# A change to a kernel

A Trainium2 kernel in raw Bass. Each change is traced through the code before it is run; then its result is given, and at the end why.

## The inputs

From the reference program:

~~~python
D_MODEL = 1024
BATCH = 1
SEQ = 512
DEPTH = 1
DEC_BATCH = 8
DEC_SEQ = 1
PAST_LEN = 2048
PAGE_SIZE = 128
HEAD_DIM = 64
N_HEADS = D_MODEL // HEAD_DIM
N_KV = 4
HPG = N_HEADS // N_KV
CMP_STRIDE = 16
CMP_BLOCK = 2 * CMP_STRIDE
CMP_HIDDEN = HEAD_DIM
SEL_BLOCK = 64
N_SELECT = 16
WINDOW = 512
Q_BLOCK = 128
S5_WIDTH = D_MODEL // 2
S5_CH = 16
S5_GROUPS = S5_WIDTH // S5_CH
S5_STATE = 64
D_FF = 4 * D_MODEL
D_Q = N_HEADS * HEAD_DIM
D_KV = N_KV * HEAD_DIM
D_IN = D_Q + 6 * D_KV + 3 * N_HEADS + S5_WIDTH + 2 * D_MODEL
SPLITS = [D_Q, D_Q + 6 * D_KV, D_Q + 6 * D_KV + 3 * N_HEADS, D_Q + 6 * D_KV + 3 * N_HEADS + S5_WIDTH]
EPS = 1e-6
NEG = -1e30
FORCE = 1e4
WIN_CACHE = min(WINDOW, PAST_LEN)
N_PAGES = PAST_LEN // PAGE_SIZE
N_PHYS = DEC_BATCH * N_PAGES + max(1, (DEC_BATCH * N_PAGES) // 4)
kernel_name = 'nsa_s5_gated_hybrid_step'
~~~

The reference program's inputs, by name, type and shape:

~~~text
x_prompt: float32 [1, 512, 1024]
x_sample: float32 [8, 1, 1024]
cache_kv_cmp: float32 [160, 128, 2, 4, 64]
cache_kv_slc: float32 [160, 128, 2, 4, 64]
state_kv_win: float32 [8, 512, 2, 4, 64]
state_s5: float32 [8, 32, 64, 2]
page_table: int32 [8, 16]
norm_mix_pre: float32 [1024]
norm_mix_post: float32 [1024]
norm_mlp_pre: float32 [1024]
norm_mlp_post: float32 [1024]
w_in: float32 [1024, 5168]
cmp_pe_k: float32 [32, 64]
cmp_w1_k: float32 [32, 64, 64]
cmp_w2_k: float32 [64, 64]
cmp_pe_v: float32 [32, 64]
cmp_w1_v: float32 [32, 64, 64]
cmp_w2_v: float32 [64, 64]
s5_a_re: float32 [32, 64]
s5_a_im: float32 [32, 64]
s5_log_dt: float32 [32]
s5_b_re: float32 [32, 64, 16]
s5_b_im: float32 [32, 64, 16]
s5_c_re: float32 [32, 16, 64]
s5_c_im: float32 [32, 16, 64]
s5_d: float32 [512]
s5_w_glu: float32 [512, 512]
s5_b_glu: float32 [512]
w_branch_nsa: float32 [1024, 1024]
w_branch_s5: float32 [512, 1024]
w_out: float32 [1024, 1024]
w_mlp_up: float32 [1024, 4096]
w_mlp_down: float32 [4096, 1024]
~~~

## The kernel

This version passes the check below. Parts that the changes do not touch are left out, as marked.

~~~python
from contextlib import ExitStack
import numpy as np
import concourse.bass as bass
from concourse import mybir
ALU = mybir.AluOpType
ACT = mybir.ActivationFunctionType
AX = mybir.AxisListType.X
F32 = mybir.dt.float32
BF16 = mybir.dt.bfloat16
I32 = mybir.dt.int32
P = 128
D = 1024
KD = D // P
T = 512
TT = T // P
NB = 8
NT = T + NB
# ... lines 18 to 21 left out
NG, HPG, DH = 4, 4, 64
# ... lines 23 to 36 left out
NCOL = NK + NB
# ... lines 38 to 51 left out
NS = 3
CO_ID = 0
# ... lines 54 to 98 left out
W_OUT, W_UP = 16, 20
SU += [(kind, c, x) for kind, c in MLP_SEQ for x in range(4)]
W_END = len(SU) - 4
# ... lines 102 to 163 left out
def build(nc, a):
    with ExitStack() as ctx:
        def sb(name, shape, dt=F32):
            return ctx.enter_context(nc.sbuf_tensor(name, shape, dt))
        def sem(name):
            return ctx.enter_context(nc.semaphore(name))
# ... lines 170 to 174 left out
        QO = sb("QO", [P, 2 * KD * NT])
        KVU = sb("KVU", [P, 12 * NT])
        kvs = sb("kvs", [NB, 3 * KVW])
        R = sb("R", [P, 17920])
# ... lines 179 to 185 left out
        ident = consts[:, CO_ID:CO_ID + P]
# ... lines 187 to 191 left out
        gT = tiny(2 * KD).rearrange("p (w k) -> p w k", w=2)
# ... lines 193 to 200 left out
        ssq, rstd = tiny(5), tiny(5)
        epsb = tiny(1)
# ... lines 203 to 214 left out
        pmx = tiny(4)
        PS = ctx.enter_context(nc.psum_tensor("PS", [P, 8, 512], F32))
# ... lines 217 to 240 left out
        yg_ready = sem("yg_ready")
        ssq_ready = sem("ssq_ready")
# ... lines 243 to 257 left out
        ends_full = sem("ends_full")
        ends_free = sem("ends_free")
# ... lines 260 to 266 stand in the diff
        keys_pool = [sem(f"keys_pool{i}") for i in range(7)]
        kt_ready = sem("kt_ready")
        qm_zero = sem("qm_zero")
        qm_ready = sem("qm_ready")
# ... lines 271 to 277 stand in the diff
        w1_in = sem("w1_in")
        xt_full = sem("xt_full")
# ... lines 280 to 320 left out
        tu_ready = sem("tu_ready")
        tm_ready = sem("tm_ready")
# ... lines 323 to 328 stand in the diff
        ws_ready = sem("ws_ready")
        pr_full = sem("pr_full")
        pr_copied = sem("pr_copied")
        pr_added = sem("pr_added")
        mid_ready = sem("mid_ready")
        sum_ready = sem("sum_ready")
        yt_full = sem("yt_full")
        yt_sq = sem("yt_sq")
# ... lines 337 to 360 left out
        UC = QO[:, KD * NT:KD * NT + NST * UCW].rearrange("p (i k) -> p i k", i=NST)
        KPS = QO[:, 6464:6976].rearrange("p (i c) -> p i c", i=NST)
        DI = QO[:, 6976:7488].rearrange("p (i c) -> p i c", i=NST)
        I4 = QO[:, 7488:7520]
        STS = QO[:, 4160:4416].rearrange("p (c r) -> p c r", r=2)
        STP = QO[0:NST, 4416:4672].rearrange("p (c r) -> p c r", r=2)
        nat = QO[0:NST, 3120:3504].rearrange("p (k c) -> p k c", k=3)
        ldt2 = QO[0:NST, 3504:3506]
        gnat = QO[0:2 * KD, 3520:3648]
# ... lines 370 to 376 stand in the diff
        EXT = (PS[:, 6, :], KVU[:, 1040:1552])
        BAS = KVU[:, 4 * NT:4 * NT + 2048].rearrange("p (r i t) -> p r i t", r=2, i=NST)
        st0 = KVU[:, 0:256]
        zst = QO[:, 6224:6224 + 2 * NT].rearrange("p (s t) -> p s t", s=2)
        kst = QO[:, 7264:8288].rearrange("p (s t c) -> p s t c", s=2, t=TT)
# ... lines 382 to 387 left out
        XT = QO[:, 6224:8272].rearrange("p (s c) -> p s c", s=4)
# ... lines 389 to 398 left out
        SA = QO[:, 4160:6209]
        SAT = SA[:, 0:2048].rearrange("p (x a t) -> p a x t", a=4, t=32)
        SW = R[:, 13921:14434]
# ... lines 402 to 413 left out
        PTA = R[:, 1536:4096].rearrange("p (g c) -> p g c", c=P)
# ... lines 415 to 423 left out
        PTPC = [R[:, c:c + 512].rearrange("p (g c) -> p g c", g=NG) for c in (14784, 15296, 15808, 1024)]
        PCF = [R[:, c:c + 512].rearrange("p (h n) -> p h n", n=32) for c in (15968, 16796, 17308, 3072)]
        PCP = [x[:, :, 0:NCP] for x in PCF]
        sgl = R[:, 0:4 * NT].rearrange("p (k t) -> p k t", t=NT)
        RES = [KVU[:, 2 * NT * j:2 * NT * j + 2 * NT].rearrange("p (s t) -> p s t", s=2) for j in range(4)]
        mT = R[:, 14 * NT:22 * NT].rearrange("p (k t) -> p k t", t=NT)
        zo = R[:, 0:8 * NT].rearrange("p (k t) -> p k t", t=NT)
        TO = R[:, 4160:7280].rearrange("p (i k t) -> p i k t", i=3, k=4)
# ... lines 432 to 438 stand in the diff
        TF = R[:, 8320:11440].rearrange("p (i k t) -> p i k t", i=3, k=4)
        TH = R[:, 11440:14560].rearrange("p (i k t) -> p i k t", i=3, k=4)
        WSB = [R[:, 14560:16608], QO[:, 0:2048], QO[:, 5 * D:7 * D]]
        CXB = [[R[:, c:c + HALF] for c in (16608, 16868, 17128, 17388)],
               [QO[:, c:c + HALF] for c in (2048, 2308, 2568, 2828)],
               [R[:, c:c + HALF] for c in (4160, 4420, 4680, 4940)],
               [KVU[:, c:c + HALF] for c in (4160, 4420, 4680, 5760)]]
        def weight_sums(w):
            ws = WSB[0 if w % 2 == 0 else 1 if w < W_OUT else 2].rearrange("p (i k c) -> p i k c", i=4, k=4)
            return [ws[:, j, 0:2] if SU[w][0] == "s5" else ws[:, j] for j in range(4)]
        def unit_work(w):
            return CXB[0 if w % 2 == 0 else 1 if w < W_OUT else 2 if w < W_UP else 3]
        yacc = KVU[:, 0:KD * NT].rearrange("p (k t) -> p k t", t=NT)
        ytp = R[:, 0:TT * D].rearrange("p (t d) -> p t d", d=D)
        yts = R[0:NB, 8320:8320 + D]
        def unit_blocks(w):
            kind, c, x = SU[w]
            lo, hi = slice(0, HALF), slice(HALF, NT)
            if w < W_OUT:
                dst = RES[("ga", "gb", "na", "s5").index(kind)]
                return dst[:, 0, lo], dst[:, 0, hi], dst[:, 1, lo], dst[:, 1, hi]
            dst = zo if kind == "out" else F[:, c % 2] if kind == "up" else yacc
            return dst[:, 2 * x, lo], dst[:, 2 * x, hi], dst[:, 2 * x + 1, lo], dst[:, 2 * x + 1, hi]
        YT_AFTER = {W_OUT + 1: (0, (0, 1)), W_OUT + 2: (0, (2, 3)), W_OUT + 3: (0, (6, 7)),
                    W_END + 1: (1, (0, 1)), W_END + 2: (1, (2, 3)), W_END + 3: (1, (6, 7))}
        YT_INSIDE = {W_OUT + 3: (0, (4, 5)), W_END + 3: (1, (4, 5))}
        NONE = (0, ())
        YT_BASE = (W_OUT, W_END)
        def yt_tiles(table, w):
            g, tiles = table.get(w, NONE)
            return [(g, m) for m in tiles]
# ... lines 470 to 528 left out
        CW = [(0, NB, 0, kind) for kind in range(2)]
# ... lines 530 to 551 left out
        def scale_probs(eng, n, i, x, j, c0):
# ... lines 553 to 555 left out
            S = PP[:, n % 2, j, c0:c0 + P * (t + 1)]
# ... lines 557 to 566 left out
        def _(sp):
            sp.dma_start(consts[:, 0:P], a["consts"][:, 0:P]).then_inc(consts_in, 16)
            for t in range(TT):
                sp.dma_start(xtm[:, t, :], a["x_prompt"][0, P * t:P * t + P, :]).then_inc(x_in[t], 16)
            sp.dma_start(xtm[0:NB, TT, :], a["x_sample"].rearrange("b o d -> (b o) d")).then_inc(x_in[TT], 16)
# ... lines 572 to 607 left out
            for n, (kind, arg, count, _) in enumerate(PLAN):
# ... lines 609 to 612 left out
                S = slab(n)
                done = slab_in[n % NS]
                if kind == "win":
                    c0, w = arg
                    sp.dma_start(S[:, 0:KD * w].rearrange("p (k c) -> p k c", c=w),
                                 wq[:, :, c0:c0 + w]).then_inc(done, 16)
# ... lines 619 to 630 left out
                elif kind == "q":
                    dst = S.rearrange("p (k h j d) -> p k h j d", k=KD, h=HPG, j=2)
                    for j in range(2):
                        for h in range(HPG):
                            c0 = ((2 * arg[0] + j) * HPG + h) * DH
                            sp.dma_start(dst[:, :, h, j, :], wq[:, :, c0:c0 + DH]).then_inc(done, 16)
                    if n == 1:
                        state_load()
                elif kind == "cmp":
                    for s_ in kv_store:
                        sp.wait_ge(s_, 16)
                    for q in range(4):
                        sp.dma_start(S[32 * q:32 * q + 32, 0:2048], a["kv_cmp_prompt"].rearrange(
                            "o (n q s) k g d -> q (o n) (s k g d)", q=4, s=4)[q]).then_inc(done, 16)
                    key_loads(14, 15)
                elif kind == "winrows":
                    kv, bh = arg
                    dst = S.rearrange("p (b g c) -> p b g c", b=4, g=4)
                    for b4 in range(4):
                        src = a["state_kv_win"][4 * bh + b4 if kv else 2 * b4 + bh].rearrange("(g t) k x d -> t k g (x d)", t=P)[:, kv]
                        sp.dma_start(dst[:, b4], src).then_inc(done, 16)
                elif kind == "vpage":
                    dst = S.rearrange("p (x c) -> p x c", x=16)
                    for x in range(16):
                        at = slab_page(arg, x)
                        v = sp.value_load(pages[0:1, at:at + 1], min_val=0, max_val=N_PHYS - 1)
                        sp.dma_start(dst[:, x, :], slc[bass.DynSlice(v, 1)].rearrange("o t c -> (o t) c")
                                     [:, 256:512]).then_inc(done, 16)
                elif kind == "glu":
                    sp.dma_start(S[:, 0:2048].rearrange("p (k c) -> p k c", k=4),
                                 a["s5_w_glu"].rearrange("(k p) c -> p k c", p=P)).then_inc(done, 16)
                elif kind == "gate":
                    dst = S.rearrange("p (w k c) -> p w k c", w=2, c=2 * P)
                    for w in range(2):
                        c0 = C_GM + w * D + 2 * P * arg[0]
                        sp.dma_start(dst[:, w], wq[:, :, c0:c0 + 2 * P]).then_inc(done, 16)
                elif kind == "branch":
                    c0 = 2 * P * arg[0]
                    dst = S[:, 0:2048].rearrange("p (k c) -> p k c", c=2 * P)
                    wn = a["w_branch_nsa"].rearrange("(q j h d) c -> q j d h c", q=2, j=2, h=HPG)
                    for q in range(2):
                        for j in range(2):
                            sp.dma_start(dst[64 * j:64 * j + 64, 4 * q:4 * q + 4, :],
                                         wn[q, j][:, :, c0:c0 + 2 * P]).then_inc(done, 16)
                    sp.dma_start(S[:, 2048:3072].rearrange("p (k c) -> p k c", c=2 * P),
                                 a["w_branch_s5"].rearrange("(k p) c -> p k c", p=P)[:, :, c0:c0 + 2 * P]
                                 ).then_inc(done, 16)
                elif kind == "out":
                    sp.dma_start(S.rearrange("p (k c) -> p k c", c=512),
                                 a["w_out"].rearrange("(k p) c -> p k c", p=P)[:, :, 512 * arg[0]:512 * arg[0] + 512]
                                 ).then_inc(done, 16)
                elif kind == "up":
                    sp.dma_start(S.rearrange("p (k c) -> p k c", c=512),
                                 a["w_mlp_up"].rearrange("(k p) c -> p k c", p=P)
                                 [:, :, D * arg[0] + 512 * arg[1]:D * arg[0] + 512 * arg[1] + 512]).then_inc(done, 16)
                elif kind == "down":
                    sp.dma_start(S.rearrange("p (k c) -> p k c", c=512),
                                 a["w_mlp_down"].rearrange("(k p) c -> p k c", p=P)
                                 [:, KD * arg[0]:KD * arg[0] + KD, 512 * arg[1]:512 * arg[1] + 512]).then_inc(done, 16)
        ROWS = [P] * TT + [NB]
# ... lines 691 to 693 left out
        def _(pool):
            n_ch = [0]
            def link(ins):
                n_ch[0] += 1
                ins.then_inc(pool_ch, 1)
                pool.wait_ge(pool_ch, n_ch[0])
# ... lines 700 to 756 left out
            for n, (kind, arg, _, count) in enumerate(PLAN):
# ... lines 758 to 760 left out
                b, half = arg
                for c in range(2):
                    pool.indirect_dma_start(
                        slab(n)[:, 2048 * c:2048 * c + 2048], None, cmp_rows, bass.IndirectOffsetOnAxis(
                            ap=row_cmp[:, 4 * b + 2 * half + c:4 * b + 2 * half + c + 1], axis=0)).then_inc(rows_in[n % NS], 16)
# ... lines 766 to 776 left out
                ins.then_inc(as_p, 1)
            pool.dma_start(a["kv_win_sample"][:, 0:WIN - 1].rearrange("b t k g d -> b (t k g d)"),
# ... lines 779 to 787 stand in the diff
                    G(C12, u2, p5, ALU.add).then_inc(mid_ready, 1)
                    pool.wait_ge(pr_added, 5 * w + 3)
                    G(C22, u3, p5, ALU.add).then_inc(sum_ready, 1)
                    continue
                pool.wait_ge(pr_added, 5 * w - 5)
                G(C11, C11, q1, ALU.add)
                G(C22, C22, p5, ALU.add)
                pool.wait_ge(pr_added, 5 * w + 1)
                link(G(C12, C12, p5, ALU.add))
                G(C12, C12, u2, ALU.add).then_inc(mid_ready, 1)
# ... lines 798 to 803 stand in the diff
            n_ch = [0]
            def link(ins):
                n_ch[0] += 1
                ins.then_inc(act_ch, 1)
                act.wait_ge(act_ch, n_ch[0])
            def root(c0, c1, rows):
                return nc.scalar.activation(ssq[0:rows, c0:c1], ssq[0:rows, c0:c1], ACT.Sqrt, scale=1.0 / D,
                                            bias=epsb[0:rows, :])
            def rms(src, junk_, ready):
                for t, r in enumerate(ROWS):
                    ready(t)
                    link(nc.scalar.activation(junk_[0:r, :], src[0:r, t, :], ACT.Square,
                                              accum_out=ssq[0:r, t:t + 1]))
                    root(t, t + 1, r).then_inc(root_ready, 1)
            for k, name in enumerate(("s5_a_re", "s5_a_im")):
                act.dma_start(nat[:, k, :], a[name].rearrange("(i g) n -> i (g n)", g=2)).then_inc(par_in, 16)
            act.dma_start(ldt2, a["s5_log_dt"].rearrange("(i g) -> i g", g=2)).then_inc(par_in, 16)
            for w, name in enumerate(("norm_mix_pre", "norm_mlp_pre")):
                act.dma_start(gnat[KD * w:KD * w + KD, :], a[name].rearrange("(k p) -> k p", p=P)).then_inc(gains_in, 16)
            act.wait_ge(par_in, 16 * N_PAR)
            nc.scalar.activation(nat[:, 2, :].rearrange("p (g n) -> p g n", g=2),
                                 ldt2.unsqueeze(2).to_broadcast([NST, 2, N5]), ACT.Copy).then_inc(nat_ready, 1)
# ... lines 826 to 828 left out
            rms(xtm, junk, lambda t: act.wait_ge(x_in[t], 16))
# ... lines 830 to 832 left out
            nc.scalar.activation(sh, ang2, ACT.Sin, scale=0.5).then_inc(trig_ready, 1)
            for r, name in enumerate(("s5_c_re", "s5_c_im")):
# ... lines 835 to 837 left out
            def chunk_copies(ii):
# ... lines 839 to 845 left out
                nc.scalar.activation(UC[96:128, ii::4, NB + NK:UCW], uT[rows, :, T:NT],
                                     ACT.Copy).then_inc(chunks_ready, 1)
# ... lines 848 to 857 left out
            for u, unit in enumerate(UNITS):
# ... lines 859 to 861 left out
                if kind == "gemm" and unit[4][0] != "gn":
                    to = unit[4]
                    scale = 1.0
                    if to[0] == "u":
                        dst = uT[:, to[1], :]
                    elif to[0] == "q":
                        dst = qT[:, to[1], :]
                        scale = DH ** -0.5
                    elif to[1] > 0 and to[2] < 2:
                        act.wait_ge(kt_ready, 2)
                        dst = kT[:, 2 * (to[1] - 1) + to[2], :]
                    else:
                        dst = zst[:, to[2] % 2, :]
# ... lines 875 to 879 left out
                elif kind == "tr":
# ... lines 881 to 883 left out
                    if c > 0 and m >= 2:
                        dst = vtm[:, :, 256 * (c - 1) + P * (m - 2):256 * (c - 1) + P * (m - 1)]
                    else:
                        dst = kst[:, nkv % 2]
                    nc.scalar.activation(kvs[:, KVW * c + P * m:KVW * c + P * m + P], pr[0:NB, 1, 0:P], ACT.Copy)
                    nc.scalar.activation(dst, pr[:, 0, :].rearrange("p (t c) -> p t c", t=TT),
                                         ACT.Copy).then_inc(pair_free, 1)
# ... lines 891 to 893 left out
                    act.dma_start(out, dst).then_inc(kv_store[nkv % 4], 16)
# ... lines 895 to 904 left out
                elif kind == "ct":
# ... lines 906 to 908 left out
                    src = pr[:, 0, :].rearrange("p (i g c) -> p g i c", g=2, c=C5)
                    for g in range(2):
                        rows = slice(64 * g, 64 * g + 64)
                        nc.scalar.activation(C0P[rows, r, :, 16 * g:16 * g + 16], src[rows, g], ACT.Copy,
                                             scale=-1.0 if r else 1.0)
# ... lines 914 to 916 left out
                elif kind == "y":
                    ii = unit[1]
                    rows = slice(32 * ii, 32 * ii + 32)
                    src = pr[:, :, 0:2 * NCOL].rearrange("p h (m k) -> p h m k", m=2)
# ... lines 921 to 956 left out
            def xt_evac(r, w):
# ... lines 958 to 961 left out
                nc.scalar.activation(XT[:, r % 4, 0:w], PS[:, bank, 0:w], ACT.Copy).then_inc(xt_ready, 1)
# ... lines 963 to 985 left out
            for v in range(10):
# ... lines 987 to 995 left out
                if v < 9:
                    dst = PTPC[v] if v < 4 else PTA[:, 4 * v - 16:4 * v - 12, :]
# ... lines 998 to 1003 left out
            for n in range(NTK + 3):
                if 2 <= n <= NTK + 1:
# ... lines 1006 to 1010 left out
                    nc.scalar.activation(blocks(m, PTP[:, m % 2, 0, :], P * (t + 1)),
                                         blocks(m, PS[:, 5, :], P * (t + 1)), ACT.Copy).then_inc(at_a, 1)
# ... lines 1013 to 1020 left out
                if n >= 3 and TASKS[n - 3][3] == 1:
                    act.wait_ge(ao_full, n - 2)
                    nx = TASKS[n - 3][4]
                    nc.scalar.activation(out_block(n - 3), PS[:, 7, 0:P * nx].rearrange("p (x c) -> p x c", x=nx),
                                         ACT.Copy).then_inc(ao_free, 1)
# ... lines 1026 to 1031 left out
            def gates(w):
                if 0 <= w < W_OUT and SU[w][0] in ("ga", "gb"):
                    act.wait_ge(pr_added, 5 * w + 5)
# ... lines 1035 to 1044 stand in the diff
                        nc.scalar.activation(sqj[:, t, :], bank_of("t", g, m)[:, P * t:P * t + P], ACT.Square,
                                             accum_out=sqm[:, t, m:m + 1])
                    nc.scalar.activation(sqj[0:NB, TT, :], bank_of("s", g, m)[0:NB, 0:P], ACT.Square,
                                         accum_out=sqm[0:NB, TT, m:m + 1]).then_inc(yt_sq, 1)
            for w in range(len(SU)):
                q1, p5 = unit_work(w)[0:2]
                if w >= 2:
                    act.wait_ge(pr_added, 5 * (w - 1))
                    act.wait_ge(sum_ready, w - 1)
                for i, to in ((1, q1), (2, p5)):
                    act.wait_ge(pr_full, 7 * w + i)
                    nc.scalar.activation(to, product_of(w, i), ACT.Copy).then_inc(pr_copied, 1)
                gates(w - 1)
                if w == W_OUT:
                    act.wait_ge(pr_added, 5 * W_OUT)
                    act.wait_ge(sum_ready, W_OUT)
                    act.dma_start(x1[:, 0:TT, :], a["x_prompt"].rearrange("o (t p) d -> p (o t) d", p=P)
                                  ).then_inc(x2_in, 16)
# ... lines 1063 to 1081 stand in the diff
                    act.dma_start(a["y_sample"].rearrange("b o d -> (b o) d"), x1[0:NB, TT, :]).then_inc(stores, 16)
            act.wait_ge(stores, 16 * 8)
        @block.vector
        def _(dve):
            n_ch = [0]
            def link(ins):
                n_ch[0] += 1
                ins.then_inc(dve_ch, 1)
# ... lines 1090 to 1096 stand in the diff
                        w = ROWS[t]
                        dve.wait_ge(xnt_full, v + 1)
                        V.tensor_tensor(hT[:, 4 * half:4 * half + 4, P * t:P * t + w],
                                        PS[:, 4 + v % 4, 0:4 * w].rearrange("p (k c) -> p k c", k=4),
                                        gains[:, 4 * half:4 * half + 4].unsqueeze(2).to_broadcast([P, 4, w]),
                                        ALU.mult).then_inc(xnt_free, 1)
# ... lines 1103 to 1115 stand in the diff
                evac(4)
            dve.wait_ge(par_full, 1)
            V.tensor_copy(par3, PS[:, 0, 0:3 * NST]).then_inc(par_ready, 1)
            dve.wait_ge(gains_full, 1)
            V.tensor_copy(gflat, PS[:, 1, 0:2 * KD]).then_inc(gains_ready, 1)
# ... lines 1121 to 1124 left out
            link(V.tensor_scalar(s5t, ang, 1.0 / TWO_PI, None, ALU.mult))
            link(V.tensor_scalar(s5t, s5t, RND, RND, ALU.add, ALU.subtract))
# ... lines 1127 to 1133 stand in the diff
            link(V.tensor_tensor(abr, mag, cs, ALU.mult))
            link(V.tensor_tensor(abi, mag, sn, ALU.mult))
# ... lines 1136 to 1139 left out
            link(V.reciprocal(den, den))
# ... lines 1141 to 1309 left out
            def permute(w):
                if w >= len(CW):
                    return
                k, b, half, kind = CW[w]
# ... lines 1314 to 1433 left out
            V.reduce_max(dmx[:, 1:2], pmx, AX, negate=True).then_inc(samax, 1)
# ... lines 1435 to 1454 left out
            for n in range(NTK + 2):
                if n < NTK:
# ... lines 1457 to 1459 left out
                    S = PS[:, bank:bank + 2, :]
                    if nx == 2:
                        S = S.rearrange("p j (x c) -> p (j x) c", x=2)
# ... lines 1463 to 1466 left out
                if 1 <= n <= NTK:
# ... lines 1468 to 1470 left out
                    V.reciprocal(ainv[:, k:k + 2 * nx], asm[:, k:k + 2 * nx]).then_inc(as_rec, 1)
# ... lines 1472 to 1492 left out
            def weight_sum(w, i):
                n, A11, A12, A21, A22 = unit_weights(w)
                S1, S2, S3, S4 = weight_sums(w)
                if i == 0:
# ... lines 1497 to 1499 left out
                    link(V.tensor_tensor(S1, A21, A22, ALU.add))
# ... lines 1501 to 1513 left out
            def row_scales(which):
                dve.wait_ge(yt_sq, KD * which + KD)
                V.tensor_reduce(ssq[:, 0:TT], sqm[:, 0:TT, :], AX, ALU.add)
# ... lines 1517 to 1523 stand in the diff
                                       ALU.mult, ALU.add).then_inc(x1_ready, 1)
            dve.wait_ge(ao_free, NTK // 2)
# ... lines 1526 to 1538 left out
            ins.then_inc(ot_done, 1)
            dve.wait_ge(ot_done, 1)
            token_sums(oT, TO).then_inc(to_ready, 1)
            dve.wait_ge(os5_ready, 4)
            token_sums(uT, TU, 2).then_inc(tu_ready, 1)
            def yt_gain(g, m):
                dve.wait_ge(yt_full, KD * g + m + 1)
                c = slice(P * m, P * m + P)
                sample = yts[:, c] if g else ytm[0:NB, TT, c]
                prompt = ytp[:, :, c] if g else ytm[:, 0:TT, c]
                V.tensor_tensor(sample, bank_of("s", g, m)[0:NB, 0:P], gain[0:NB, c], ALU.mult)
                V.tensor_tensor(prompt, bank_of("t", g, m).rearrange("p (t c) -> p t c", t=TT),
                                gain[:, c].unsqueeze(1).to_broadcast([P, TT, P]), ALU.mult).then_inc(yg_ready, 1)
# ... lines 1552 to 1560 left out
            for w, (kind, c, x) in enumerate(SU):
# ... lines 1562 to 1564 left out
                def add_product(i, to, other):
                    dve.wait_ge(pr_full, 7 * w + i)
                    V.tensor_tensor(to, product_of(w, i), other, ALU.add).then_inc(pr_added, 1)
# ... lines 1568 to 1576 left out
                dve.wait_ge(pr_added, 5 * w + 1)
# ... lines 1578 to 1581 left out
                if w in (W_OUT + 1, W_END + 1):
                    dve.wait_ge(gain_in, 16 if w < W_UP else 32)
# ... lines 1584 to 1588 left out
                else:
                    dve.wait_ge(pr_added, 5 * w + 3)
                add_product(7, C21, C21 if adds_up(w) else u3)
                dve.wait_ge(pr_added, 5 * w + 5)
# ... lines 1593 to 1603 left out
                if w < W_OUT:
                    merge(kind, x)
                if w == W_OUT - 2:
                    V.tensor_tensor(TH[:, 0], mT[:, 0:4, HALF:NT], mT[:, 0:4, 0:HALF], ALU.subtract
                                    ).then_inc(tm_ready, 1)
                if w == W_OUT - 1:
# ... lines 1610 to 1615 left out
                for g, m in yt_tiles(YT_AFTER, w):
                    yt_gain(g, m)
# ... lines 1618 to 1637 stand in the diff
                    pe.wait_ge(xn_ready, first // 2 + t + 1)
# ... lines 1639 to 1646 stand in the diff
                    pe.wait_ge(pair_free, u - 1)
            def gemm(u, lhs, rhs, w=P):
                n = len(lhs)
                for hf in range(2):
                    for k in range(n):
                        ins = M(pair(u)[0:w, hf, 0:HALF], lhs[k], rhs[k][:, HALF * hf:HALF * hf + HALF],
                                start=(k == 0), stop=(k == n - 1))
                return ins
            def back(u, src, w=P):
                for t in range(TT):
                    tp(pair(u)[:, 0, w * t:w * t + w], src[0:w, P * t:P * t + P], w)
                return tp(pair(u)[0:NB, 1, 0:w], src[0:w, T:NT], w)
# ... lines 1659 to 1661 left out
            for k in range(3):
                ins = tp(PS[:, 0, NST * k:NST * k + NST], nat[:, k, :], NST)
# ... lines 1664 to 1670 stand in the diff
                if unit[0] == "gemm":
                    last_of[SLAB[unit[1]]] = u
            def projection(u, unit):
# ... lines 1674 to 1676 left out
                if kind == "gemm":
# ... lines 1678 to 1681 left out
                    S = slab(n)[:, 0:KD * width].rearrange("p (k c) -> p k c", c=width)
                    ins = gemm(u, [S[:, k, P * m:P * m + w] for k in range(KD)], [hT[:, k, :] for k in range(KD)], w)
# ... lines 1684 to 1688 left out
                if kind == "tr":
                    c, m = unit[1:]
                    src = kT[:, 2 * (c - 1) + m, :] if c > 0 and m < 2 else zst[:, m % 2, :]
                    ins = back(u, src)
                elif kind == "trg":
                    for t in range(TT):
                        tp(pr[:, 0, 48 * t:48 * t + 48], gsT[:, P * t:P * t + P], 48)
                    ins = tp(pr[0:NB, 1, 0:48], gsTs[0:48, :], 48)
                elif kind == "ft":
                    _, ri, q = unit
                    pe.wait_ge(bb_ready, 1)
                    for i in range(8):
                        ins = tp(pr[:, i // 4, P * (i % 4):P * (i % 4) + P], FP[:, ri, 8 * q + i, :])
# ... lines 1702 to 1791 left out
            def layer1(w):
                k, b, half, kind = CW[w]
# ... lines 1794 to 1838 left out
            def head_probs(v):
# ... lines 1840 to 1842 left out
                if v < 9:
                    for g in range(4):
                        if v < 4:
                            src = PCF[v][:, 4 * g:4 * g + 4, :].rearrange("p h n -> p (h n)")
                        elif v < 8:
                            src = SA[:, P * (4 * v - 16 + g):P * (4 * v - 16 + g) + P]
                        else:
                            src = SW[:, P * g:P * g + P]
# ... lines 1851 to 1859 left out
            def key_t(r):
# ... lines 1861 to 1865 left out
                S = slab(n).rearrange("p (b g c) -> p b g c", b=4, g=4)
# ... lines 1867 to 1902 left out
            M(PS[:, 5, 65:66], PERM, gd[:, 1:2], start=True, stop=True).then_inc(selx_full, 1)
# ... lines 1904 to 1947 left out
            def decode_values(kind, bh, q):
# ... lines 1949 to 1960 left out
                S = slab(n).rearrange("p (b g c) -> p b g c", b=4, g=4)
# ... lines 1962 to 1990 left out
            S = slab(n)[:, 0:2048].rearrange("p (k c) -> p k c", k=4)
# ... lines 1992 to 1998 left out
            for bh in range(2):
                ins = tp(PS[0:DH, 5, P * bh:P * bh + P], OS[:, bh, :])
# ... lines 2001 to 2003 left out
            def wait_bank(*use):
# ... lines 2005 to 2010 left out
                elif what == "p":
                    pe.wait_ge(pr_added, 5 * w + i - 2)
                else:
                    pe.wait_ge(yt_sq, KD * w + i + 1)
                    pe.wait_ge(yg_ready, KD * w + i + 1)
            def product(w, i, lhs, rhs):
                wait_bank("p", w, i)
                nk = 2 if SU[w][0] == "s5" else 4
                for k in range(nk):
                    ins = M(product_of(w, i), lhs[:, k, :], rhs[:, k, :], start=(k == 0), stop=(k == nk - 1))
                ins.then_inc(pr_full, 1)
            def yt_backs(tiles):
# ... lines 2023 to 2028 stand in the diff
                    wait_bank("s", g, m)
                    for t in range(TT):
                        tp(bank_of("t", g, m)[:, P * t:P * t + P], src[:, m, P * t:P * t + P])
# ... lines 2032 to 2038 stand in the diff
                if kind in ("ga", "gb", "up"):
                    B, TB = hT, TH
                elif kind == "na":
                    B, TB = oT, TO
                    pe.wait_ge(to_ready, 1)
                elif kind == "s5":
                    B, TB = uT, TU
                    pe.wait_ge(tu_ready, 1)
                elif kind == "out":
                    B, TB = mT, TH
                    pe.wait_ge(mix_ready, 2)
                else:
                    B, TB = F[:, c % 2], TH if c == 3 else TF
# ... lines 2052 to 2057 left out
                product(w, 1, A11, B11)
                pe.wait_ge(ws_ready, w + 1)
                if w in (0, W_UP):
                    pe.wait_ge(th_ready, 1 if w == 0 else 2)
                if w == W_OUT:
# ... lines 2063 to 2065 left out
                product(w, 2, S1, TB[:, 0])
                if w == W_OUT:
                    pe.wait_ge(tm_ready, 2)
                product(w, 3, S2, TB[:, 1])
                if w == W_OUT:
                    pe.wait_ge(mix_ready, 4)
                product(w, 4, S4, B22)
                if w == W_OUT:
                    pe.wait_ge(tm_ready, 4)
                product(w, 5, S3, B12)
                yt_backs(yt_tiles(YT_INSIDE, w))
                if w == 0:
                    pe.wait_ge(ot_done, 1)
                product(w, 6, A12, B21)
                product(w, 7, A22, TB[:, 2])
                if kind in ("gb", "s5") or w >= W_OUT and x % 2 == 1:
                    pe.wait_ge(pr_full, 7 * w + 7)
                    pe.sem_inc(slab_used, 1)
                yt_backs(yt_tiles(YT_AFTER, w))
INPUTS = ["x_prompt", "x_sample", "cache_kv_cmp", "cache_kv_slc", "state_kv_win", "state_s5", "page_table",
          "norm_mix_pre", "norm_mix_post", "norm_mlp_pre", "norm_mlp_post", "w_in",
          "cmp_pe_k", "cmp_w1_k", "cmp_w2_k", "cmp_pe_v", "cmp_w1_v", "cmp_w2_v",
          "s5_a_re", "s5_a_im", "s5_log_dt", "s5_b_re", "s5_b_im", "s5_c_re", "s5_c_im", "s5_d", "s5_w_glu",
          "s5_b_glu", "w_branch_nsa", "w_branch_s5", "w_out", "w_mlp_up", "w_mlp_down"]
KVS = (2, NG, DH)
OUTPUTS = [("y_prompt", (1, T, D)), ("y_sample", (NB, 1, D)),
# ... lines 2092 to 2111 left out
~~~

## The check

Each version is built for the chip and then run in the instruction-level simulator with its race detector on. The run must end, and the outputs must be finite and agree with the reference within bounds. A version can fail by a data race, a semaphore race, a deadlock, NaN or inf, wrong values, a read of memory that it has not written, or a refusal by the build. The simulator fills memory that was never written with NaN and refuses most reads of bytes that still belong to an earlier tile.

## Change 1, to the kernel above

~~~diff
--- before.py
+++ after.py
@@ -260,7 +260,6 @@
         h_ready = sem("h_ready")
         gp_ready = sem("gp_ready")
         tables_done = sem("tables_done")
-        out_ready = sem("out_ready")
         lag_ready = sem("lag_ready")
         toe_ready = sem("toe_ready")
         keys_sp = [sem(f"keys_sp{i}") for i in range(7)]
@@ -271,7 +270,6 @@
         qp_zero = sem("qp_zero")
         k_done = sem("k_done")
         sa_ready = sem("sa_ready")
-        sw_read = sem("sw_read")
         kv_store = [sem(f"kv_store{i}") for i in range(4)]
         stores = sem("stores")
         copies = sem("copies")
@@ -323,6 +321,8 @@
         gain_in = sem("gain_in")
         x2_in = sem("x2_in")
         x1_ready = sem("x1_ready")
+        x1s_ready = sem("x1s_ready")
+        ys_scaled = sem("ys_scaled")
         f_ready = sem("f_ready")
         th_ready = sem("th_ready")
         tf_ready = sem("tf_ready")
@@ -370,7 +370,7 @@
         bld = R[:, 0:512].rearrange("p (r i c) -> p r i c", r=2, i=NST)
         bwk = R[:, 512:1536].rearrange("p (r i c) -> p r i c", r=4, i=NST)
         xtm = KVU[:, 0:5 * D].rearrange("p (t d) -> p t d", d=D)
-        xn = QO[:, 0:2 * D].rearrange("p (s d) -> p s d", s=2)
+        diag = QO[:, 0:2 * P].rearrange("p (s c) -> p s c", s=2)
         junk = QO[:, 2 * D:3 * D]
         pgf, pgr = QO[:, 7520:7648], QO[:, 7648:7680]
         W5 = [R[:, 14848:14848 + T]] + [QO[:, c:c + T] for c in (6464, 6976, 7488)]
@@ -432,7 +432,7 @@
         TU = R[:, 2080:3640].rearrange("p (i k t) -> p i k t", i=3, k=2)
         ytm = KVU[:, 0:5 * D].rearrange("p (t d) -> p t d", d=D)
         x1 = QO[:, 0:5 * D].rearrange("p (t d) -> p t d", d=D)
-        xn2 = QO[:, 5 * D:7 * D].rearrange("p (s d) -> p s d", s=2)
+        diag2 = QO[:, 5 * D:5 * D + 2 * P].rearrange("p (s c) -> p s c", s=2)
         gain = QO[:, 7 * D:8 * D]
         sqj = KVU[:, 5 * D:5 * D + 5 * P].rearrange("p (t c) -> p t c", t=5)
         F = R[:, 0:2 * KD * NT].rearrange("p (s k t) -> p s k t", s=2, k=KD)
@@ -779,9 +779,16 @@
                            a["state_kv_win"][:, 1:WIN].rearrange("b t k g d -> b (t k g d)")
                            ).then_inc(copies, 16)
             G = nc.gpsimd.tensor_tensor
+            def sample_add(which, y):
+                if which == 0:
+                    pool.wait_ge(x2_in, 32)
+                pool.wait_ge(ys_scaled, which + 1)
+                G(x1[0:NB, TT, :], x1[0:NB, TT, :], y, ALU.add).then_inc(x1s_ready, 1)
             for w in range(len(SU)):
                 q1, p5, u2, u3 = unit_work(w)
                 C11, C12, C21, C22 = unit_blocks(w)
+                if w == W_UP:
+                    sample_add(0, ytm[0:NB, TT, :])
                 pool.wait_ge(pr_copied, 2 * w + 2)
                 if not adds_up(w):
                     pool.wait_ge(pr_added, 5 * w + 1)
@@ -798,6 +805,7 @@
                 pool.wait_ge(pr_added, 5 * w + 3)
                 G(C22, C22, u3, ALU.add)
                 G(C21, C21, u3, ALU.add).then_inc(sum_ready, 1)
+            sample_add(1, yts)
             pool.wait_ge(copies, 16)
         @block.scalar
         def _(act):
@@ -1035,10 +1043,13 @@
                     act.wait_ge(sum_ready, w + 1)
                     g = RES[("ga", "gb").index(SU[w][0])]
                     nc.scalar.activation(g, g, ACT.Sigmoid).then_inc(sig_ready, 1)
+            def sample_scale(which, y):
+                act.wait_ge(ssq_ready, 2 * which + 2)
+                nc.scalar.activation(y, y, ACT.Copy, scale=rstd[0:NB, TT:5]).then_inc(ys_scaled, 1)
             def row_squares(tiles):
                 for g, m in tiles:
                     done = KD * g + m
-                    act.wait_ge(yg_ready, done + 1)
+                    act.wait_ge(yt_full, done + 1)
                     if done:
                         act.wait_ge(yt_sq, done)
                     for t in range(TT):
@@ -1063,19 +1074,23 @@
                     act.dma_start(x1[0:NB, TT, :], a["x_sample"].rearrange("b o d -> (b o) d")).then_inc(x2_in, 16)
                     act.dma_start(gain, a["norm_mix_post"].rearrange("(o d) -> o d", o=1).to_broadcast([P, D])
                                   ).then_inc(gain_in, 16)
+                if w == W_OUT + 1:
+                    nc.scalar.activation(pmx[:, 0:1], epsb, ACT.Sqrt)
                 row_squares(yt_tiles(YT_INSIDE, w) + yt_tiles(YT_AFTER, w))
                 if w == W_UP - 1:
                     act.wait_ge(ssq_ready, 1)
                     root(0, TT, P)
                     root(TT, TT + 1, NB).then_inc(root_ready, 1)
-                    rms(x1, R[:, 0:D], lambda t: act.wait_ge(x1_ready, t + 1))
+                    sample_scale(0, ytm[0:NB, TT, :])
+                    rms(x1, R[:, 0:D], lambda t: act.wait_ge(x1_ready, t + 1) if t < TT else act.wait_ge(x1s_ready, 1))
                     act.dma_start(gain, a["norm_mlp_post"].rearrange("(o d) -> o d", o=1).to_broadcast([P, D])
                                   ).then_inc(gain_in, 16)
-            act.wait_ge(ssq_ready, 2)
+            act.wait_ge(ssq_ready, 3)
             root(0, TT, P)
             root(TT, TT + 1, NB).then_inc(root_ready, 1)
+            sample_scale(1, yts)
             for t in range(5):
-                act.wait_ge(x1_ready, 6 + t)
+                act.wait_ge(x1_ready if t < TT else x1s_ready, 5 + t if t < TT else 2)
                 if t < TT:
                     act.dma_start(a["y_prompt"][0, P * t:P * t + P, :], x1[:, t, :]).then_inc(stores, 16)
                 else:
@@ -1090,7 +1105,7 @@
                 dve.wait_ge(dve_ch, n_ch[0])
             V = nc.vector
             V.memset(epsb, EPS).then_inc(eps_ready, 1)
-            def pre_norm(first, src, dst, gains, roots, make=None):
+            def pre_norm(first, scales, gains, roots, make=None):
                 def evac(t):
                     for half in range(2):
                         v = first + 2 * t + half
@@ -1103,13 +1118,13 @@
                 if make:
                     make(0)
                 for t, r in enumerate(ROWS):
-                    if make and t + 1 < len(ROWS):
+                    if make and t + 1 < TT:
                         make(t + 1)
                     dve.wait_ge(root_ready, roots + t + 1)
                     link(V.reciprocal(rstd[0:r, t:t + 1], ssq[0:r, t:t + 1]))
                     if t >= 2:
                         dve.wait_ge(xnt_full, first + 2 * (t - 1))
-                    V.tensor_scalar(dst[0:r, t % 2, :], src[0:r, t, :], rstd[0:r, t:t + 1], None,
+                    V.tensor_scalar(scales[0:r, t % 2, 0:r], ident[0:r, 0:r], rstd[0:r, t:t + 1], None,
                                     ALU.mult).then_inc(xn_ready, 1)
                     if t:
                         evac(t - 1)
@@ -1127,7 +1142,7 @@
             link(V.scalar_tensor_tensor(ang2, s5t, -6.28125, ang, ALU.mult, ALU.add))
             link(V.scalar_tensor_tensor(ang2, s5t, -(TWO_PI - 6.28125), ang2, ALU.mult, ALU.add))
             V.tensor_scalar(ang2, ang2, 3.1415925, -3.1415925, ALU.min, ALU.max).then_inc(ang_ready, 1)
-            pre_norm(0, xtm, xn, gT[:, 0, :], 0)
+            pre_norm(0, diag, gT[:, 0, :], 0)
             dve.wait_ge(trig_ready, 1)
             link(V.tensor_tensor(s5t, sh, sh, ALU.mult))
             link(V.tensor_scalar(cs, s5t, -2.0, 1.0, ALU.mult, ALU.add))
@@ -1517,7 +1532,8 @@
                 V.tensor_reduce(ssq[0:NB, TT:5], sqm[0:NB, TT:5, :], AX, ALU.add).then_inc(ssq_ready, 1)
                 dve.wait_ge(root_ready, 6 + 6 * which)
                 V.reciprocal(rstd[:, 0:TT], ssq[:, 0:TT])
-                link(V.reciprocal(rstd[0:NB, TT:5], ssq[0:NB, TT:5]))
+                V.reciprocal(rstd[0:NB, TT:5], ssq[0:NB, TT:5]).then_inc(ssq_ready, 1)
+                dve.wait_ge(ssq_ready, 2 * which + 2)
             def add(t):
                 r = ROWS[t]
                 V.scalar_tensor_tensor(x1[0:r, t, :], ytm[0:r, t, :], rstd[0:r, t:t + 1], x1[0:r, t, :],
@@ -1618,20 +1634,19 @@
                 if w == W_UP - 1:
                     row_scales(0)
                     dve.wait_ge(x2_in, 32)
-                    pre_norm(10, x1, xn2, gT[:, 1, :], 6, add)
+                    pre_norm(10, diag2, gT[:, 1, :], 6, add)
                     dve.wait_ge(xnt_free, 20)
                     token_sums(hT, TH).then_inc(th_ready, 1)
             row_scales(1)
-            for t, r in enumerate(ROWS):
-                y = ytp[:, t, :] if t < TT else yts
-                V.scalar_tensor_tensor(x1[0:r, t, :], y, rstd[0:r, t:t + 1], x1[0:r, t, :],
+            for t in range(TT):
+                V.scalar_tensor_tensor(x1[:, t, :], ytp[:, t, :], rstd[:, t:t + 1], x1[:, t, :],
                                        ALU.mult, ALU.add).then_inc(x1_ready, 1)
         @block.tensor
         def _(pe):
             M = nc.tensor.matmul
             def tp(out, in_, rows=P):
                 return nc.tensor.transpose(out, in_, ident[0:rows, 0:rows])
-            def norm_transposes(first, src):
+            def norm_transposes(first, src, scales):
                 for v0, (t, half) in enumerate(NORM_UNITS):
                     v = first + v0
                     r = ROWS[t]
@@ -1639,8 +1654,9 @@
                     if v >= 4:
                         pe.wait_ge(xnt_free, v - 3)
                     for k in range(4):
-                        ins = tp(PS[:, 4 + v % 4, r * k:r * k + r],
-                                 src[0:r, t % 2, P * (4 * half + k):P * (4 * half + k) + P], r)
+                        ins = M(PS[:, 4 + v % 4, r * k:r * k + r],
+                                src[0:r, t, P * (4 * half + k):P * (4 * half + k) + P], scales[0:r, t % 2, 0:r],
+                                start=True, stop=True)
                     ins.then_inc(xnt_full, 1)
             def open_pair(u):
                 if u >= 2:
@@ -1664,7 +1680,7 @@
             ins.then_inc(par_full, 1)
             pe.wait_ge(gains_in, 32)
             tp(PS[:, 1, 0:2 * KD], gnat, 2 * KD).then_inc(gains_full, 1)
-            norm_transposes(0, xn)
+            norm_transposes(0, xtm, diag)
             pe.wait_ge(xnt_free, 10)
             last_of = {}
             for u, unit in enumerate(UNITS):
@@ -2023,6 +2039,8 @@
                 for g, m in tiles:
                     src = yacc if g else zo
                     if m % 2 == 0:
+                        pe.wait_ge(pr_added, 5 * (YT_BASE[g] + m // 2) + 4)
+                    else:
                         pe.wait_ge(pr_added, 5 * (YT_BASE[g] + m // 2) + 5)
                         pe.wait_ge(sum_ready, YT_BASE[g] + m // 2 + 1)
                     wait_bank("t", g, m)
@@ -2032,7 +2050,7 @@
                     tp(bank_of("s", g, m)[0:NB, 0:P], src[:, m, T:NT]).then_inc(yt_full, 1)
             for w, (kind, c, x) in enumerate(SU):
                 if w == W_UP:
-                    norm_transposes(10, xn2)
+                    norm_transposes(10, x1, diag2)
                     pe.wait_ge(xnt_free, 20)
                 n, A11, A12, A21, A22 = unit_weights(w)
                 S1, S2, S3, S4 = weight_sums(w)
~~~

### Trace

1. Hunks in order.
- Semaphores `out_ready` and `sw_read` go. `x1s_ready` and `ys_scaled` arrive.
- `xn` (QO 0:2048) becomes `diag` (QO 0:256). `xn2` (QO 5120:7168) becomes `diag2` (QO 5120:5376).
- Pool gains `sample_add`, called at `w == W_UP` and after the loop.
- ACT gains `sample_scale`. `row_squares` waits on `yt_full` instead of `yg_ready`. A dummy Sqrt writes `pmx[:, 0:1]`. The `ssq_ready` and `x1_ready` counts move.
- DVE `pre_norm` scales `ident` instead of the rows, `make` stops at TT, and `row_scales` increments `ssq_ready` twice.
- PE `norm_transposes` becomes a matmul of the raw rows with the diagonal.
- `yt_backs` splits its waits between even and odd m.

2. Semaphore names. Two are removed and two added, so the count is unchanged. No printed line uses the removed pair; left-out lines cannot be checked.

3. The diagonal matmul. For t=0, `src[0:128, 0, 128 cols]` is the stationary operand and `scales[0:128, 0, 0:128]` the moving one. The result is [128,128] with column i multiplied by rstd[i], which equals the scaled transpose. For t=4, K=8, M=128, N=8 and the output is [128, 8]. Four such outputs fill one bank, 512 fp32 at most. Each has `start=True, stop=True`; the Trainium skill's PSUM page says a first matmul clears bits and not data, so the neighbouring outputs survive.

4. Does DVE read `ident` before it lands? DVE waits `par_full` 1 earlier, which PE signals after transposes that themselves read `ident`. PE's consts wait is in left-out lines, but those transposes need it. Ordered through PE.

5. Slot reuse of `diag`. At t=2 DVE waits `xnt_full >= 2`, so both halves of t=0 are done. At t=4 it waits 6, so t=2 is done. PE waits `xn_ready` 1..5, then 6..10. Both directions hold. `diag2` lies inside the old `xn2`, so it takes no new bytes.

6. PE now reads `xtm` later than DVE did. DVE's own later writes follow `evac(4)`, which waits `xnt_full` 10. ACT's projection outputs follow PE gemms, queued after these reads. The state load into `st0` (KVU 0:256) touches only t=0; its wait is left out. No printed writer gets ahead.

7. Counts. `root_ready`: 5 from the first rms, 6 from the first row scale, 11 after the second rms, 12 at the end; DVE waits 6 and 12. `ssq_ready`: 1 and 2, then 3 and 4; ACT waits 1, 2, 3, 4 in that order. `x1_ready`: add(0..3) give 4, the final loop 5..8, and ACT waits 1..4 then 5..8. `x1s_ready` waits are 1 and 2. All agree.

8. Sample row, first pass. DMA fills x1 (`x2_in` 32 is the full sum of two loads). DVE writes `ytm[0:NB, TT]`, then signals `ssq_ready` 2. ACT scales in place and gives `ys_scaled` 1; Pool adds and gives `x1s_ready` 1; ACT squares and roots; DVE then rewrites rstd column 4 only after `root_ready` 11. The read of rstd by ACT precedes that. PE reads x1 row 4 after `xn_ready` 10. The Pool operands are all SBUF.

9. Can Pool's wait at w=20 close a cycle? ACT's `sample_scale(0)` sits in w=19 and needs DVE's w=19 work, which needs Pool's sums up to 19, already issued. ACT then waits for Pool, which waits for nothing further. No cycle. `CXB[3]` (KVU 4160 on) overlaps the sample y, but its first writes, at w=21, come after ACT's wait for `x1s_ready` 1.

10. Second pass: `yts` is scaled after `ssq_ready` 4, and Pool waits `ys_scaled` 2. The store waits `x1s_ready` 2. Sound.

11. `yt_backs`, m=0: the tile holds C11 and C12 of unit 16. `pr_added` 5*16+4 covers products 3 to 6. Pool's writes of C12 end with `mid_ready`, which DVE has to take before its own product goes into C12; the lines for products 3 to 6 are left out. C21 and C22 belong to the odd tile, which still waits for +5 and `sum_ready`. Nothing printed contradicts the split.

12. Dummy Sqrt: `pmx` was last read by `reduce_max` long before, and the result is unused.

13. `row_squares`. For tile (0,0), PE ends with `tp(bank_of("s", g, m)...).then_inc(yt_full, 1)`. DVE's `yt_gain` waits `dve.wait_ge(yt_full, KD * g + m + 1)`, i.e. 1, and reads both banks as tensor inputs. ACT formerly waited `yg_ready` 1, DVE's completion. Now it waits `act.wait_ge(yt_full, done + 1)`, also 1, and reads the same two banks with Square.

14. Does anything else order the two? `if done: act.wait_ge(yt_sq, done)` names only ACT's own count, and for done=0 not even that. DVE has no `yt_sq` wait inside `yt_gain`. For m=5, ACT waits `yt_full` 6 and `yt_sq` 5, DVE waits `yt_full` 6: again the same release. The last tile, g=1 m=7, waits 16 on both. `wait_bank` protects only PE's next write.

15. Are two reads harmless? The values do not conflict as bytes, but the PSUM page of the Trainium skill states that ScalarE-read with VectorE-read on one bank and quadrant raises `PSUM_COLLISION`, and colliding readers mostly get wrong data. Both reads cover all 128 partitions of the "t" bank and partitions 0:8 of the "s" bank, so quadrants coincide. The removed wait was the only printed order between them.

16. Weighing. The diagonal matmul, the sample row through ACT and Pool, and the counters all close. The unordered pair at step 13 is met at the first transposed tile of the output projection, and recurs for all 16 tiles. The remaining doubt is whether the detector counts two reads as a bank conflict. Forecast: a race report on the PSUM bank between ACT's Square and DVE's gain multiply.

Verdict before the run: it fails with a data race (chance of passing: 42 in 100).

### Result

The version failed with a data race.

~~~text
PsumBankConflict: PSUM bank conflict (core 0): Activation READ(PS) and the earlier DVE READ(PS) both use PSUM bank 6, partitions 0-31, and nothing orders them: the earlier instruction is DVE instruction #964 and engine Activation is only synchronized with DVE instructions through #953.
Prior Instruction I-7341 : DVE TensorTensor out=[dt.float32@KVU_set:[[6240, 128], [1024, 4], [1, 128]]] in=[dt.float32@PS_set+3072:[[4096, 128], [1, 512]], dt.float32@QO_set+7168:[[8320, 128], [0, 4], [1, 128]]] op=AluOpType.mult  update:S[yg_ready]++1
Current Instruction I-5042 : ACT Activation wait:S[yt_full]>=1 out=[dt.float32@KVU_set+5120:[[6240, 128], [1, 128]], dt.float32@small_set+363:[[1696, 128], [1, 1]]] in=[dt.float32@PS_set+3072:[[4096, 128], [1, 128]], 0, 1, 0] func=ActivationFunctionType.Square 
~~~

## Trying a fix

Steps 13 to 15 found it: ACT's Square I-5042, released by `yt_full` 1, and DVE's gain multiply I-7341 (#964) read bank 6 unordered, ACT being synchronized only through #953. The repair must make ACT wait for DVE's `yg_ready`; that one line in `row_squares` serves all tiles.

~~~diff
--- before.py
+++ after.py
@@ -1050,5 +1050,5 @@
                 for g, m in tiles:
                     done = KD * g + m
-                    act.wait_ge(yt_full, done + 1)
+                    act.wait_ge(yg_ready, done + 1)
                     if done:
                         act.wait_ge(yt_sq, done)
~~~

DVE increments `yg_ready` on the prompt multiply, after its sample multiply, so both bank reads precede ACT's Squares, for all sixteen tiles. DVE waits for no `yt_sq` of a tile before multiplying it, so no cycle arises. The diagonal matmuls, the sample row's path through Pool and the new counts stay. The message came before the second norm, so a later fault in those parts could still show; the counts traced give no sign of one. Chance of passing: 88 in 100.

The patched version passed the check.

The pass confirms that waiting on `yg_ready` orders both bank reads in the simulator; the patched version was not run on a chip. The patch cures the fault. It gives up one line of the change, the overlap of ACT's Squares with DVE's multiply of the same tile. The try's "must" is too strong: the opposite order, ACT on `yt_full` and DVE's `yt_gain` on `yt_sq`, would also order the two reads. It was not run, and whether it closes a cycle rests partly on left-out lines. The other hunks passed together, and none was tested alone.

## Why change 1 failed

The deciding rule is stated by the message and by the Trainium skill's PSUM page: two engines on one bank and quadrant collide, reads against reads included. Before the change, `act.wait_ge(yg_ready, done + 1)` put every Square after DVE's read. By that page a chip is harmed too when the two reads overlap in time, with `PSUM_COLLISION` and mostly wrong data for the readers; this was not run on a chip.

The trace in hindsight. The forecast of the trace was right. Steps 13 to 15 decided it, and the message settles the doubt in step 16 whether the detector counts two reads. Steps 2, 4, 6 and 11 leaned on left-out lines, and step 12's "long before" is an estimate of order. The patched version keeps the diagonal matmul, the sample row through ACT and Pool, and the counters, and it passed, which supports steps 3 to 11 in the simulator.

To carry over. When a change replaces a wait on another reader's completion by a wait on the producer, list every engine that reads or writes that PSUM bank and quadrant and check that semaphores still order each pair of accesses by two different engines, reads against reads included.
